# A change to a kernel

A Trainium2 kernel in raw Bass. Each change is traced through the code before it is run; then its result is given, and at the end why.

## The inputs

From the reference program:

~~~python
D_MODEL = 1024
BATCH = 1
SEQ = 128
DEPTH = 1
DEC_BATCH = 1
DEC_SEQ = 512
PAST_LEN = 128
GRID_W = 64
RMS_EPS = 1e-6
DN_HEADS = 8
DN_DK = 128
DN_DV = 128
DN_WK = DN_HEADS * DN_DK
DN_WV = DN_HEADS * DN_DV
DN_CONV = 3
DN_CHUNK = 64
NA_HEADS = 8
NA_HD = 64
NA_W = NA_HEADS * NA_HD
NA_KR = 8
NA_KC = 16
NA_QCB = 16
NA_SLAB = 32
NA_NCB = GRID_W // NA_QCB
FFN_HIDDEN = -(-8 * D_MODEL // (3 * 256)) * 256
OFF_Z = 2 * DN_WK + DN_WV
OFF_BETA = OFF_Z + DN_WV
OFF_A = OFF_BETA + 2 * DN_HEADS
OFF_NA = OFF_A + 2 * DN_HEADS
OFF_GATE = OFF_NA + 3 * NA_W
N_IN = OFF_GATE + 2 * D_MODEL
kernel_name = 'hybrid_deltanet_natten_dit_step'
_drawn_inputs = setup_inputs
def setup_inputs(seed: int = 0) -> dict:
    key = jax.random.key(seed)
    ks = jax.random.split(key, 26)
    f32 = jnp.float32
    D = D_MODEL
    def nrm(k, shape, s):
        return jax.random.normal(k, shape, f32) * s
    dt = jnp.exp(jax.random.uniform(ks[13], (DEPTH, 2, DN_HEADS), f32, math.log(1e-3), math.log(1e-1)))
    return {
        'x_prompt': nrm(ks[0], (BATCH, SEQ, D), 1.0),
        'x_sample': nrm(ks[1], (DEC_BATCH, DEC_SEQ, D), 1.0),
        'c': nrm(ks[2], (DEC_BATCH, D), 1.0),
        'cache_na_k': nrm(ks[3], (DEC_BATCH, DEPTH, PAST_LEN, NA_HEADS, NA_HD), 1.0),
        'cache_na_v': nrm(ks[4], (DEC_BATCH, DEPTH, PAST_LEN, NA_HEADS, NA_HD), 1.0),
        'state_dn': nrm(ks[5], (DEC_BATCH, DEPTH, 2, DN_HEADS, DN_DK, DN_DV), DN_DK ** -0.5),
        'c_ctx': nrm(ks[6], (D,), 1.0),
        'w_ada': nrm(ks[7], (DEPTH, D, 6 * D), 0.5 * D ** -0.5),
        'b_ada': nrm(ks[8], (DEPTH, 6 * D), 0.02),
        'norm1_g': 1.0 + nrm(ks[9], (DEPTH, D), 0.02),
        'w_in': nrm(ks[10], (DEPTH, D, N_IN), D ** -0.5),
        'dn_conv': nrm(ks[11], (DEPTH, DN_CONV, 2 * DN_WK + DN_WV), DN_CONV ** -0.5),
        'dn_a_log': jnp.log(jax.random.uniform(ks[12], (DEPTH, 2, DN_HEADS), f32, 1.0, 16.0)),
        'dn_dt_bias': dt + jnp.log(-jnp.expm1(-dt)),
        'dn_norm_g': 1.0 + nrm(ks[14], (DEPTH, DN_DV), 0.02),
        'w_pa': nrm(ks[15], (DEPTH, DN_WV, D), DN_WV ** -0.5),
        'na_qnorm_g': 1.0 + nrm(ks[16], (DEPTH, NA_HD), 0.02),
        'na_knorm_g': 1.0 + nrm(ks[17], (DEPTH, NA_HD), 0.02),
        'na_rpb': nrm(ks[18], (DEPTH, NA_HEADS, 2 * NA_KR - 1, 2 * NA_KC - 1), 0.1),
        'w_pb': nrm(ks[19], (DEPTH, NA_W, D), NA_W ** -0.5),
        'w_out': nrm(ks[20], (DEPTH, D, D), D ** -0.5),
        'norm2_g': 1.0 + nrm(ks[21], (DEPTH, D), 0.02),
        'ffn_w1': nrm(ks[22], (DEPTH, D, FFN_HIDDEN), D ** -0.5),
        'ffn_w3': nrm(ks[23], (DEPTH, D, FFN_HIDDEN), D ** -0.5),
        'ffn_w2': nrm(ks[24], (DEPTH, FFN_HIDDEN, D), FFN_HIDDEN ** -0.5),
    }
def setup_inputs(seed=0):
    import zlib
    import numpy as np
    out = dict(_drawn_inputs(seed))
    spreads = {}
    factors = {'cache_na_k': 5.32,
     'cache_na_v': 3.913,
     'state_dn': 6.653,
     'dn_norm_g': 26.873,
     'na_qnorm_g': 8.0,
     'na_knorm_g': 8.21,
     'na_rpb': 64.0,
     'norm2_g': 8.0}
    for name, (base, spread) in spreads.items():
        noise = np.random.default_rng([zlib.crc32(name.encode()), seed]).standard_normal(out[name].shape)
        drawn = base * np.exp(spread * noise) if base else spread * noise
        out[name] = jnp.asarray(drawn.astype(out[name].dtype))
    for name, factor in factors.items():
        out[name] = (out[name] * factor).astype(out[name].dtype)
    return out
~~~

## The kernel

This version passes the check below. Parts that the changes do not touch are left out, as marked.

~~~python
from contextlib import ExitStack
import numpy as np
import concourse.bass as bass
from concourse import mybir
F32 = mybir.dt.float32
ACT = mybir.ActivationFunctionType
ALU = mybir.AluOpType
AX = mybir.AxisListType
ds = bass.ds
P = 128
D = 1024
KD = D // P
CTX, LAT = 128, 512
TOK = LAT + CTX
NT = TOK // P
CT = LAT // P
EPS = 1e-6
H, DK = 8, 128
U = 2 * NT
OFF_Z = 3 * D
OFF_BETA = OFF_Z + D
OFF_NA = OFF_BETA + 4 * H
NA_H, NA_D = 8, 64
NA_W = NA_H * NA_D
OFF_GATE = OFF_NA + 3 * NA_W
FFN = 2816
KF = FFN // P
KP = NA_W // P
GRID_W, ROWS = 64, 8
KR, KC = 8, 16
# ... lines 31 to 55 left out
class Steps:
    def __init__(self, sem, names):
        self.sem, self.names, self.at = sem, names, {n: i + 1 for i, n in enumerate(names)}
        assert len(self.at) == len(names), names
        self.n, self.next = len(names), 0
    def done(self, ins, name):
        assert self.names[self.next % self.n] == name, (self.names[self.next % self.n], name)
        self.next += 1
        ins.then_inc(self.sem, 1)
    def value(self, turn, name):
        return (turn + 1) * self.n + self.at[name]
def wait_apart(e, passed, *waits):
    values = [value if isinstance(value, int) else e.to_reg(value) for _, value in waits]
    e.wait_ge(passed, 1)
    for (sem, _), value in zip(waits, values):
        e.wait_ge(sem, value)
# ... lines 72 to 82 left out
def act_steps():
    names = ["decay", "silu q", "silu k", "silu v", "square", "norm", "kq", "k rows", "L diag", "L pairs", "P5", "Y5", "P6", "Y6"]
    for s in range(NT):
        if s:
            names += [f"qs {s} {d}" for d in "fb"]
# ... lines 88 to 93 stand in the diff
    for n in (1, 2, 3, 4):
        names += [f"P{n}", f"X{n}", f"XT{n}"]
# ... lines 96 to 102 left out
UNITS = [(hh, c) for hh in range(2) for c in range(NT)]
NU = len(UNITS)
# ... lines 105 to 126 left out
def build(nc, A):
    top = ExitStack()
    with top:
        def sb(name, shape, stack=top):
            return stack.enter_context(nc.sbuf_tensor(name, shape, F32))
        def sem(name):
            return top.enter_context(nc.semaphore(name))
# ... lines 134 to 141 left out
        xT = sb("xT", [P, KD, TOK])
        hT = sb("hT", [P, KD, TOK])
        oT = sb("oT", [P, H, TOK])
# ... lines 145 to 150 stand in the diff
        w_in = A["w_in"][0].rearrange("(k p) n -> p k n", p=P)
# ... lines 152 to 157 left out
        vec_out = sem("vec_out")
# ... lines 159 to 179 left out
        strip = {k: sem(f"strip_{k}") for k in "qkvz"}
# ... lines 181 to 186 stand in the diff
        pe_dn = Steps(sem("pe_dn"), pe_steps())
# ... lines 188 to 200 stand in the diff
        nss_done = sem("nss_done")
# ... lines 202 to 207 left out
        pe_na = Steps(sem("pe_na"), pe_na_steps())
        act_na = Steps(sem("act_na"), act_na_steps())
# ... lines 210 to 219 stand in the diff
        sq2_done = sem("sq2_done")
# ... lines 221 to 227 left out
        pe_f1 = Steps(sem("pe_f1"), ["a0", "b0", "a1", "b1"])
        act_f1 = Steps(sem("act_f1"), ["a0", "a1"])
        dve_f1 = Steps(sem("dve_f1"), ["h0", "h1"])
        ld_f2 = [sem(f"ld_f2{i}") for i in range(2)]
        pe_f2 = Steps(sem("pe_f2"), ["m0", "m1", "turn 0", "turn 1"])
        dve_f2 = Steps(sem("dve_f2"), ["x0", "x1"])
        act_f2 = Steps(sem("act_f2"), ["y0", "y1"])
# ... lines 235 to 239 left out
        WA = sb("WA", [P, 4, KD, P], work)
        start = work.enter_context(ExitStack())
        xin = sb("xin", [P, NT, D], start)
        rows = sb("rows", [P, 2, P], start)
# ... lines 244 to 292 left out
        orm = sb("orm", [P, NT], dn)
# ... lines 294 to 300 stand in the diff
        nrms = sb("nrms", [P, 2, NT, NA_H], na)
        nrn = sb("nrn", [P, 2, NT, NA_H], na)
        ngain = sb("ngain", [P, 2, NA_D], na)
        ck = sb("ck", [P, NA_W], na)
        cv = sb("cv", [P, NA_W], na)
        win = sb("win", [P, CT, 3 * KC], na)
        bias = sb("bias", [P, 2, ROWS, 3 * KC], na)
# ... lines 308 to 321 left out
        na.close()
        work.close()
        late = top.enter_context(ExitStack())
        act = sb("act", [P, KF, TOK], late)
# ... lines 326 to 331 stand in the diff
        dg2 = sb("dg2", [P, NT, P], late)
        xo = sb("xo", [P, 2, TOK], late)
# ... lines 334 to 336 left out
        SEG = ((0, LAT), (LAT, CTX))
        def wide(w):
            return w[:, :, :, :].rearrange("p s k c -> p (s k c)").rearrange("p (k c) -> p k c", k=KD)
# ... lines 340 to 342 left out
        def _(e):
            e.dma_start(sq_c[:, :, :], A["squares"].rearrange("p (a b) -> p a b", a=6)).then_inc(ld_const, 16)
            e.dma_start(lv_c[:, :, :], A["levels"].rearrange("p (a b) -> p a b", b=32)).then_inc(ld_const, 16)
            e.dma_start(rows[0:48, 0, :], A["b_ada"][0].rearrange("(r c) -> r c", c=P)).then_inc(ld_vec, 16)
            e.dma_start(rows[48:56, 0, :], A["norm1_g"][0].rearrange("(r c) -> r c", c=P)).then_inc(ld_vec, 16)
            e.dma_start(rows[56:64, 0, :], A["norm2_g"][0].rearrange("(r c) -> r c", c=P)).then_inc(ld_vec, 16)
            e.dma_start(rows[64:65, 0, :], A["dn_norm_g"]).then_inc(ld_vec, 16)
            e.dma_start(rows[65:73, 0, :], A["c"][0].rearrange("(r c) -> r c", c=P)).then_inc(ld_vec, 16)
            e.dma_start(rows[73:81, 0, :], A["c_ctx"].rearrange("(r c) -> r c", c=P)).then_inc(ld_vec, 16)
            e.dma_start(rows[0:72, 1, :], A["dn_conv"][0].rearrange("t (r c) -> (t r) c", c=P)).then_inc(ld_vec, 16)
            for t in range(NT):
                src = A["x_sample"][0, t * P:(t + 1) * P, :] if t < CT else A["x_prompt"][0]
# ... lines 355 to 360 left out
            with e.Fori(1, 4) as i:
                for s in range(4):
                    if s % 2 == 0:
                        e.wait_ge(ada_mm, i * 2 + (s // 2 - 1))
                    e.dma_start(WA[:, s, :, :], w_ada[:, :, ds((i * 4 + s) * P, P)]).then_inc(ld_wa[s], 16)
            for kind in "qkv":
                off = "qkv".index(kind) * D
                e.dma_start(W[:, slot[kind], :, :], w_in[:, :, off:off + P]).then_inc(ld_w[kind], 16)
            def head(h, more):
                for d in range(2):
                    e.wait_ge(pe_dn.sem, pe_dn.value(h - 1, f"ks {NT - 1} b"))
                    e.wait_ge(dve_dn.sem, dve_dn.value(h - 1, f"S {NT - 2} b"))
                    e.dma_start(S[:, d, :], A["state_dn"][0, 0, d, ds(h, 1), :, :].rearrange("o k v -> k (o v)")).then_inc(ld_S, 16)
                e.wait_ge(strip["z"], h + 1)
                e.dma_start(W[:, slot["z"], :, :], w_in[:, :, ds(OFF_Z + h * P, P)]).then_inc(ld_w["z"], 16)
                if more:
                    for kind in "qkv":
                        off = "qkv".index(kind) * D
                        e.wait_ge(strip[kind], h + 1)
                        e.dma_start(W[:, slot[kind], :, :], w_in[:, :, ds(off + (h + 1) * P, P)]).then_inc(ld_w[kind], 16)
# ... lines 381 to 399 stand in the diff
            e.dma_start(rpb_dram[0:1, 32:32 + NA_H * RPB], A["na_rpb"][0].rearrange("h a b -> (h a b)").unsqueeze(0)).then_inc(rpb_pad, 16)
            e.wait_ge(rpb_pad, 48)
            shifted = rpb_dram[0:1, 31:32]
            shifted = bass.AP(shifted.tensor, shifted.offset, [[2 * KC - 1, NA_H * (2 * KR - 1)], [-1, KC], [1, 3 * KC]])
            e.dma_start(rpb_rows_dram[:, :].rearrange("c (r x) -> r c x", x=3 * KC), shifted).then_inc(rpb_rows, 16)
            e.wait_ge(dve_dn.sem, dve_dn.value(H - 1, "o out"))
# ... lines 406 to 419 stand in the diff
                    e.dma_start(bias[r * KC:(r + 1) * KC, hh, :, :], src.rearrange("c (r x) -> c r x", r=ROWS)).then_inc(ld_bias[hh], 16)
            for hh in range(2):
                bias_in(0, hh)
            e.wait_ge(proj_out, 3 * NT)
# ... lines 424 to 433 stand in the diff
            def pair(p, more):
                following = e.snap(p + 1) if more else None
                e.wait_ge(dve_na.sem, dve_na.value(p, "k rows"))
                e.dma_start(A["new_k"][0, 0].rearrange("t h d -> t (h d)")[:, ds(p * P, P)], krow_n[:, CT, :]).then_inc(st_k, 16)
                if more:
                    for hh in range(2):
                        e.wait_ge(pool_na.sem, pool_na.value(p, f"bias {hh}"))
                        bias_in(following, hh)
            with e.Fori(0, KP - 1) as p:
                pair(p, True)
# ... lines 444 to 456 stand in the diff
                e.dma_start(W[:, i, :, :], wo[:, :, (4 + i) * P:(5 + i) * P]).then_inc(ld_o[i], 16)
            f1 = [A[w][0].rearrange("(k p) n -> p k n", p=P) for w in ("ffn_w1", "ffn_w3")]
            f2 = A["ffn_w2"][0].rearrange("(k p) n -> p k n", p=P)
            def ffn_in(f, i):
                e.dma_start(W[:, i, :, :], f1[i % 2][:, :, ds((2 * f + i // 2) * P, P)]).then_inc(ld_f[i], 16)
# ... lines 462 to 486 left out
        def _(e):
# ... lines 488 to 532 left out
            def strip_mm(kind, k, h1):
                if k == 0:
                    e.wait_ge(ld_w[kind], h1 * 16)
                for b, (a, n) in enumerate(SEG):
                    m = e.matmul(ps[:, b, 0:n], W[:, slot[kind], k, :], hT[:, k, a:a + n], start=k == 0, stop=k == KD - 1, skip_group_check=True)
                if k == KD - 1:
                    m.then_inc(strip[kind], 1)
            e.wait_ge(vec_out, 1)
            for kind, before in (("q", None), ("k", "q"), ("v", "k")):
                if before:
# ... lines 543 to 563 stand in the diff
                for d in range(2):
                    e.matmul(ps[:, 2 + d, :], sq_c[:, (GT, LT)[d], :], gm[:, d * NT:d * NT + CT, :], start=True, stop=True)
# ... lines 566 to 572 stand in the diff
                wait(act_dn, "square")
                for w in range(2):
                    for t in range(NT):
                        m = e.matmul(ps[:, 7, 256 + w * NT + t:257 + w * NT + t], sqkq[:, t, w, :], sq_c[:, ONE, 0:1], start=True, stop=True, skip_group_check=True)
# ... lines 577 to 581 left out
                wait(act_dn, "silu v")
                for w in range(2):
                    for t in range(NT):
                        at = 1 + t * P + (t == CT)
                        src = kq[:, t, 0, :] if w == 0 else conv[:, 2, at:at + P]
# ... lines 587 to 607 stand in the diff
                    else:
                        wait(act_dn, "P5")
# ... lines 610 to 630 stand in the diff
                wait(pool_dn, "A")
# ... lines 632 to 660 left out
                filler(zfill, 99)
                wait(act_dn, f"v {NT - 1} f")
                for s in (0, 2):
                    for n in (s, s + 1):
# ... lines 665 to 672 stand in the diff
                wait(dve_dn, "o normed")
                for t in range(NT):
                    dst = ps[:, 2, t * P:(t + 1) * P] if t < CT else ps[:, 3, 0:P]
                    m = e.transpose(dst, osum[:, t, :], IDN)
                pe_dn.done(m, "turn o")
            with e.Fori(0, H - 1) as h:
                head(h, True)
# ... lines 680 to 695 stand in the diff
            def pair(p):
                def wait(steps, name, turn=p):
                    e.wait_ge(steps.sem, steps.value(turn, name))
                def score(i):
# ... lines 700 to 702 left out
                    if i >= 2:
                        wait(dve_na, f"max {i - 2}")
# ... lines 705 to 710 left out
                wait(dve_na, "k rows")
                wait(act_na, "T lat", p - 1)
                wait(dve_na, "T ctx", p - 1)
                wait(act_na, "out", p - 1)
# ... lines 715 to 725 left out
                for i, (hh, c) in enumerate(UNITS):
# ... lines 727 to 736 left out
                    wait(act_na, f"PT {i}")
# ... lines 738 to 744 left out
            def product(bank, w, k_n, x, wait_k=None):
                for k in range(k_n):
                    if wait_k:
                        e.wait_ge(wait_k, k + 1)
                    for b, (a, n) in enumerate(SEG):
                        m = e.matmul(ps[:, bank + b, 0:n], w[:, k, :], x[:, k, a:a + n], start=k == 0, stop=k == k_n - 1, skip_group_check=True)
# ... lines 751 to 765 stand in the diff
                    e.wait_ge(ld_o[i], j * 16 + 16)
                    e.wait_ge(dve_wo.sem, dve_wo.value(j - 1, f"x{i}"))
                    pe_wo.done(product(2 * i, W[:, i, :, :], KD, yT), f"o{i}")
# ... lines 769 to 777 left out
            e.sem_inc(pe_f1.sem, 4)
# ... lines 779 to 802 left out
        def _(e):
# ... lines 804 to 834 left out
            e.activation(sp[:, 1, :, :], sp[:, 2, :, :], ACT.Ln, bias=1.0).then_inc(ba_act, 1)
# ... lines 836 to 841 left out
            for n in range(6):
                kind, d = (EG, EG, EK, EK, GL, GL)[n], n % 2
                src = ps[:, 2, n * 40:(n + 1) * 40].rearrange("p (t h) -> p t h", h=H)
                m = e.activation(pu[:, :, kind, d, :].rearrange("p h t -> p t h"), src, ACT.Exp)
            m.then_inc(prm_done, 1)
            def raw_out(kind, h1):
                j = "qkv".index(kind)
# ... lines 849 to 857 stand in the diff
                    e.wait_ge(steps.sem, steps.value(turn, name))
# ... lines 859 to 894 left out
                for q in (2, 3):
                    m = e.activation(LNTd[q * 32:q * 32 + 32, :, q * 32:q * 32 + 32], LNT[q * 32:q * 32 + 32, :, q * 32:q * 32 + 32], ACT.Copy)
                act_dn.done(m, "L diag")
                for p, c, u in ((0, 32, 0), (64, 96, 0), (32, 0, NT), (96, 64, NT)):
# ... lines 899 to 915 stand in the diff
                        for d in range(2):
# ... lines 917 to 934 left out
                e.wait_ge(strip["z"], h + 2)
# ... lines 936 to 938 left out
                wait(pe_dn, "ada rows")
                wait(pe_dn, "ada", h - 1)
# ... lines 941 to 946 left out
                act_dn.done(e.activation(orm[:, :], oss[:, :], ACT.Sqrt, bias=epsc[:, 0:1], scale=1.0 / DK), "o norm")
# ... lines 948 to 953 stand in the diff
            e.wait_ge(dve_dn.sem, dve_dn.value(H - 1, "o out"))
            e.wait_ge(pe_dn.sem, pe_dn.value(H - 1, "turn o"))
            e.wait_ge(pool_dn.sem, pool_dn.value(H - 1, "A"))
            for j in range(3):
                for t in range(NT):
                    n = j * NT + t
                    e.wait_ge(proj_mm, n + 1)
                    e.activation(qkv[:, j, t, :], ps[:, n % 4, :], ACT.Copy).then_inc(proj_out, 1)
# ... lines 962 to 966 left out
                if j < 2:
                    e.wait_ge(nss_done, NT * (j + 1))
                    e.activation(nrms[:, j, :, :], nss[:, j, :, :], ACT.Sqrt, bias=epsc[:, 0:1], scale=1.0 / NA_D).then_inc(nrms_done, 1)
# ... lines 970 to 972 left out
            def pair(p):
                def wait(steps, name, turn=p):
                    e.wait_ge(steps.sem, steps.value(turn, name))
# ... lines 976 to 981 left out
                for i in range(NU + 1):
                    if i < NU:
                        _, _, (lo, hi) = key_tiles(UNITS[i][1])
                        wait(dve_na, f"-max {i}")
# ... lines 986 to 993 left out
                wait(pe_na, f"PV {NU - 1}")
# ... lines 995 to 999 left out
            e.wait_ge(act_na.sem, act_na.value(KP - 1, "out"))
            e.wait_ge(dve_na.sem, dve_na.value(KP - 1, f"P {NU - 1}"))
            e.wait_ge(st_v, 16)
# ... lines 1003 to 1015 stand in the diff
            e.wait_ge(ss2_mm, 1)
            e.activation(ss2[:, :], ps[:, 0, 0:NT], ACT.Sqrt, bias=epsc[:, 0:1], scale=1.0 / D).then_inc(rms2_done, 1)
# ... lines 1018 to 1022 left out
            e.sem_inc(act_f1.sem, 2)
# ... lines 1024 to 1029 left out
            e.sem_inc(act_f2.sem, 2)
# ... lines 1031 to 1041 left out
        def _(e):
# ... lines 1043 to 1092 left out
            def head(h, more):
                def wait(steps, name, turn=h):
                    e.wait_ge(steps.sem, steps.value(turn, name))
                def done(m, name):
                    dve_dn.done(m, name)
# ... lines 1098 to 1210 left out
                wait(act_dn, "silu z")
                oh = oT[:, ds(h, 1), :].rearrange("p o c -> p (o c)")
                e.scalar_tensor_tensor(oT[:, ds(h, 1), 0:LAT].rearrange("p o c -> p (o c)"), ps[:, 2, :], cols[:, DNG:DNG + 1], zs[:, 0:LAT], ALU.mult, ALU.mult)
                done(e.scalar_tensor_tensor(oT[:, ds(h, 1), LAT:TOK].rearrange("p o c -> p (o c)"), ps[:, 3, 0:CTX], cols[:, DNG:DNG + 1], zs[:, LAT:TOK], ALU.mult, ALU.mult), "o out")
# ... lines 1215 to 1224 stand in the diff
                    e.wait_ge(nsq_done, n + 1)
                    e.tensor_reduce(nss[:, j, t, :], nsq[:, n % 2, :].rearrange("p (h d) -> p h d", d=NA_D), AX.X, ALU.add).then_inc(nss_done, 1)
# ... lines 1227 to 1234 left out
            e.tensor_scalar(ngain[:, 0, :], ngain[:, 0, :], float(NA_D) ** -0.5, None, ALU.mult).then_inc(ngain_done, 1)
            e.wait_ge(ngain_done, 1)
            e.wait_ge(nrow_done, 2)
            e.sem_inc(dve_na.sem, dve_na.n)
            e.sem_inc(st_k, 16)
            def pair(p):
                def wait(steps, name, turn=p):
                    e.wait_ge(steps.sem, steps.value(turn, name))
                wait(pe_na, "turn", p - 1)
                for j, rows_ in enumerate((qrow, krow_n)):
# ... lines 1245 to 1248 left out
                    src = qkv[:, j, :, ds(p * P, P)].rearrange("p t (h d) -> p t h d", d=NA_D)
# ... lines 1250 to 1254 left out
                for i in range(NU + 1):
                    if i < NU:
                        hh, c = UNITS[i]
                        _, _, (lo, hi) = key_tiles(c)
                        wait_apart(e, ngain_done, (pe_na.sem, pe_na.value(p, f"score {i}")), (pool_na.sem, pool_na.value(p, f"bias {hh}")))
                        add = bm[:, hh, c if c < CT else 0, lo:hi]
                        m = e.tensor_tensor_reduce(Sx[:, i % 2, lo:hi], ps[:, i % 2, lo:hi], add, 1.0, -3.0e38, ALU.add, ALU.max, mx[:, i:i + 1])
                        dve_na.done(m, f"max {i}")
                        wait(dve_na, f"max {i}")
                        dve_na.done(e.tensor_scalar(nmx[:, i:i + 1], mx[:, i:i + 1], -1.0, None, ALU.mult), f"-max {i}")
                    if i:
                        _, _, (lo, hi) = key_tiles(UNITS[i - 1][1])
                        wait(act_na, f"exp {i - 1}")
                        dve_na.done(e.reciprocal(rs[:, i - 1:i], sm[:, i - 1:i]), f"1/sum {i - 1}")
                        wait(dve_na, f"1/sum {i - 1}")
# ... lines 1270 to 1273 left out
            e.tensor_tensor(mods[:, 16:48, :], mods[:, 16:48, :], cols[:, B_ADA + 16:B_ADA + 48].unsqueeze(2).to_broadcast([P, 32, 2]), ALU.add).then_inc(mods_done, 1)
            e.wait_ge(mods_done, 1)
# ... lines 1276 to 1291 stand in the diff
                    e.wait_ge(pe_wo.sem, pe_wo.value(j, f"o{i}"))
                    for b, (a, n) in enumerate(SEG):
                        x = xT[:, ds(j * 4 + i, 1), a:a + n].rearrange("p o c -> p (o c)")
                        gate = mods[:, ds(j * 4 + i + 16, 1), b]
# ... lines 1296 to 1300 left out
            e.tensor_tensor(dg2[:, :, :], IDN.unsqueeze(1).to_broadcast([P, NT, P]), rn2[:, :].unsqueeze(2).to_broadcast([P, NT, P]), ALU.mult).then_inc(dg2_done, 1)
            e.wait_ge(rstd2_mm, 1)
            e.wait_ge(dve_wo.sem, dve_wo.value(1, "x3"))
            for k in range(KD):
                e.tensor_tensor(hT[:, k, 0:LAT], xT[:, k, 0:LAT], ps[:, 6, :], ALU.mult)
                e.tensor_tensor(hT[:, k, LAT:TOK], xT[:, k, LAT:TOK], ps[:, 7, 0:CTX], ALU.mult).then_inc(xn2_done, 1)
            e.sem_inc(dve_f1.sem, 2)
# ... lines 1308 to 1316 left out
            with e.Fori(0, KD // 2) as n:
                for i in range(2):
                    e.wait_ge(pe_f2.sem, pe_f2.value(n, f"m{i}"))
                    e.wait_ge(pe_f2.sem, pe_f2.value(n - 1, f"turn {i}"))
                    for b, (a, w) in enumerate(SEG):
                        x = xT[:, ds(2 * n + i, 1), a:a + w].rearrange("p o c -> p (o c)")
                        gate = mods[:, ds(2 * n + i + 40, 1), b]
# ... lines 1324 to 1333 left out
                def wait(steps, name, turn=h):
                    e.wait_ge(steps.sem, steps.value(turn, name))
# ... lines 1336 to 1354 left out
            e.wait_ge(act_dn.sem, act_dn.value(H - 1, "ada"))
# ... lines 1356 to 1382 left out
def kernel(**inputs):
# ... lines 1384 to 1388 left out
    A = {n: nc.dram_tensor("in_" + n, a.shape, mybir.dt.from_np(a.dtype), kind="ExternalInput").ap() for n, a in arrays.items()}
    for name, shape in _OUTS:
        A[name] = nc.dram_tensor("out_" + name, shape, F32, kind="ExternalOutput").ap()
# ... lines 1392 to 1394 left out
~~~

## The check

Each version is built for the chip and then run in the instruction-level simulator with its race detector on. The run must end, and the outputs must be finite and agree with the reference within bounds. A version can fail by a data race, a semaphore race, a deadlock, NaN or inf, wrong values, a read of memory that it has not written, or a refusal by the build. The simulator fills memory that was never written with NaN and refuses most reads of bytes that still belong to an earlier tile.

## Change 1, to the kernel above

~~~diff
--- before.py
+++ after.py
@@ -88,6 +88,8 @@
         names += [f"v {s} {d}" for d in "fb"]
         names += [f"state {d}" for d in "fb"] if not s else []
     return names + ["silu z", "ada rows", "o square", "o norm", "ada"]
+NE = 4
+assert NE * (H - 1) * P == 3 * NA_W + 2 * D
 def dve_steps():
     names = ["prm", "taps", "conv q", "conv k", "conv v", "1/norm", "beta", "-beta", "v rows", "kv ctx", "L", "L diag"]
     names += ["P0", "X0", "XT0"]
@@ -145,6 +147,8 @@
         naT = sb("naT", [P, KP, TOK])
         W = sb("W", [P, 4, KD, P])
         ps = top.enter_context(nc.psum_tensor("ps", [P, 8, 512], F32))
+        WE = naT[:, 2:4, :].rearrange("p a c -> p (a c)")[:, 0:D].rearrange("p (k c) -> p k c", k=KD)
+        stage = naT[:, 0:2, :]
         IDN = sq_c[:, ID, :]
         ONES = sq_c[:, ONE, :]
         B_ADA, N1, N2, DNG, CONV = 0, 48, 56, 64, 65
@@ -181,6 +185,11 @@
         raw = {k: sem(f"raw_{k}") for k in "qkv"}
         conv_part = sem("conv_part")
         bk_part = sem("bk_part")
+        ld_e = sem("ld_e")
+        strip_e = sem("strip_e")
+        e_out = sem("e_out")
+        st_e = [sem(f"st_e{i}") for i in range(2)]
+        ext_dram = nc.dram_tensor("ext_dram", (NE * (H - 1), P, TOK), F32)
         ld_S = sem("ld_S")
         st_S = sem("st_S")
         slot = {"q": 0, "k": 1, "v": 2, "z": 3}
@@ -188,13 +197,12 @@
         act_dn = Steps(sem("act_dn"), act_steps())
         dve_dn = Steps(sem("dve_dn"), dve_steps())
         pool_dn = Steps(sem("pool_dn"), POOL_STEPS)
-        ld_nw = [sem(f"ld_nw{j}") for j in range(3)]
+        ld_fq = [sem(f"ld_fq{j}") for j in range(3)]
         ld_nc = sem("ld_nc")
         rpb_pad = sem("rpb_pad")
         rpb_rows = sem("rpb_rows")
         ld_bias = [sem(f"ld_bias{hh}") for hh in range(2)]
         zrow_done = sem("zrow_done")
-        hg_done = sem("hg_done")
         proj_mm = sem("proj_mm")
         proj_out = sem("proj_out")
         nsq_done = sem("nsq_done")
@@ -210,10 +218,11 @@
         dve_na = Steps(sem("dve_na"), dve_na_steps())
         pool_na = Steps(sem("pool_na"), ["bias 0", "bias 1"])
         ld_m = [sem(f"ld_m{i}") for i in range(4)]
+        ld_g = [sem(f"ld_g{i}") for i in range(2)]
         mods_done = sem("mods_done")
-        pe_mg = Steps(sem("pe_mg"), ["gA", "gB", "pA", "pB"])
-        act_mg = Steps(sem("act_mg"), ["gA", "gB"])
-        dve_mg = Steps(sem("dve_mg"), ["yA", "yB", "y"])
+        pe_mg = Steps(sem("pe_mg"), ["pA0", "pB0", "pA1", "pB1"])
+        act_mg = Steps(sem("act_mg"), ["g0", "g1"])
+        dve_mg = Steps(sem("dve_mg"), ["yA0", "yB0", "y0", "yA1", "yB1", "y1"])
         ld_o = [sem(f"ld_o{i}") for i in range(4)]
         pe_wo = Steps(sem("pe_wo"), [f"o{i}" for i in range(4)])
         dve_wo = Steps(sem("dve_wo"), [f"x{i}" for i in range(4)])
@@ -294,7 +303,9 @@
         orn = sb("orn", [P, NT], dn)
         dn.close()
         na = work.enter_context(ExitStack())
-        hG = sb("hG", [P, KD, CT, P], na)
+        fq = WA[:, :, :, :].rearrange("p s k c -> p (s k c)")[:, 0:KP * TOK].rearrange("p (s c) -> p s c", s=KP)
+        fk = W[:, :, :, :].rearrange("p s k c -> p (s k c)")[:, 0:KP * TOK].rearrange("p (s c) -> p s c", s=KP)
+        fv = sb("fv", [P, KP, TOK], na)
         qkv = sb("qkv", [P, 3, NT, NA_W], na)
         nsq = sb("nsq", [P, 2, NA_W], na)
         nss = sb("nss", [P, 2, NT, NA_H], na)
@@ -326,6 +337,9 @@
         yT = act[:, 0:KD, :]
         sg = sb("sg", [P, 2, TOK], late)
         pr = sb("pr", [P, 2, TOK], late)
+        gates = act[:, KD:KD + 4, :].rearrange("p (i g) c -> p i g c", i=2)
+        sgm = act[:, KD + 4:KD + 8, :].rearrange("p (i g) c -> p i g c", i=2)
+        prod = act[:, KD + 8:KD + 12, :].rearrange("p (i g) c -> p i g c", i=2)
         W2 = sb("W2", [P, 2, KF, P], late)
         ss2 = sb("ss2", [P, NT], late)
         rn2 = sb("rn2", [P, NT], late)
@@ -381,19 +395,32 @@
                 for s in range(4):
                     e.wait_ge(pe_dn.sem, pe_dn.value(h - 1, "ada rows"))
                     e.dma_start(WA[:, s, :, :], w_ada[:, :, ds((16 + h * 4 + s) * P, P)]).then_inc(ld_wa[s], 16)
+                def extra_in(j):
+                    e.wait_ge(strip_e, h * NE + (j + 1))
+                    e.dma_start(WE, w_in[:, :, ds(OFF_NA + (h * NE + j) * P, P)]).then_inc(ld_e, 16)
+                def extra_store(j):
+                    e.wait_ge(e_out, h * NE + (j + 2))
+                    e.dma_start(ext_dram[ds(h * NE + j, 1), :, :].rearrange("o p c -> p (o c)"), stage[:, j % 2, :]).then_inc(st_e[j % 2], 16)
+                if more:
+                    extra_in(0)
+                    for j in (1, 2, 3):
+                        extra_in(j)
+                        extra_store(j - 1)
                 for d in range(2):
                     e.wait_ge(act_dn.sem, act_dn.value(h, f"state {'fb'[d]}"))
                     e.dma_start(A["new_state"][0, 0, d, ds(h, 1), :, :].rearrange("o k v -> k (o v)"), Sc[:, d, :]).then_inc(st_S, 16)
+                if more:
+                    extra_store(3)
             e.wait_ge(ada_mm, 9)
             with e.Fori(0, H - 1) as h:
                 head(h, True)
             head(H - 1, False)
+            for i in range(2):
+                e.wait_ge(st_e[i], 16 * NE // 2 * (H - 1) + 16)
+            e.dma_start(fk, ext_dram[KP:2 * KP, :, :].rearrange("s p c -> p s c")).then_inc(ld_fq[1], 16)
+            e.wait_ge(pe_dn.sem, pe_dn.value(H - 1, "ada rows"))
+            e.dma_start(fq, ext_dram[0:KP, :, :].rearrange("s p c -> p s c")).then_inc(ld_fq[0], 16)
             e.wait_ge(st_S, 16 * 2 * H + 32)
-            na_w = w_in[:, :, OFF_NA:OFF_NA + 3 * NA_W]
-            e.wait_ge(pe_dn.sem, pe_dn.value(H - 1, "ada rows"))
-            e.dma_start(wide(WA), na_w[:, :, 0:NA_W]).then_inc(ld_nw[0], 16)
-            e.wait_ge(strip["z"], H + 1)
-            e.dma_start(wide(W), na_w[:, :, NA_W:2 * NA_W]).then_inc(ld_nw[1], 16)
             e.wait_ge(zrow_done, 1)
             e.dma_start(rpb_dram[0:1, 0:32], zrow[:, :]).then_inc(rpb_pad, 16)
             e.dma_start(rpb_dram[0:1, 32 + NA_H * RPB:], zrow[:, :]).then_inc(rpb_pad, 16)
@@ -406,14 +433,13 @@
             e.wait_ge(act_dn.sem, act_dn.value(H - 1, "ada"))
             e.wait_ge(pe_dn.sem, pe_dn.value(H - 1, "turn o"))
             e.wait_ge(pool_dn.sem, pool_dn.value(H - 1, "A"))
+            e.dma_start(fv[:, :, :], ext_dram[2 * KP:3 * KP, :, :].rearrange("s p c -> p s c")).then_inc(ld_fq[2], 16)
             e.dma_start(ck[:, :], A["cache_na_k"][0, 0].rearrange("t h d -> t (h d)")).then_inc(ld_nc, 16)
             e.dma_start(cv[:, :], A["cache_na_v"][0, 0].rearrange("t h d -> t (h d)")).then_inc(ld_nc, 16)
             e.dma_start(win[:, :, :], A["window"].rearrange("p (c x) -> p c x", c=CT)).then_inc(ld_nc, 16)
             e.dma_start(ngain[:, 0, :], A["na_qnorm_g"].partition_broadcast(P).rearrange("p o d -> p (o d)")).then_inc(ld_nc, 16)
             e.dma_start(ngain[:, 1, :], A["na_knorm_g"].partition_broadcast(P).rearrange("p o d -> p (o d)")).then_inc(ld_nc, 16)
             e.wait_ge(rpb_rows, 16)
-            e.wait_ge(proj_mm, NT)
-            e.dma_start(wide(WA), na_w[:, :, 2 * NA_W:3 * NA_W]).then_inc(ld_nw[2], 16)
             def bias_in(p, hh):
                 for r in range(ROWS):
                     src = rpb_rows_dram[:, ds(((2 * p + hh) * (2 * KR - 1) + KR - 1 - r) * 3 * KC, ROWS * 3 * KC)]
@@ -424,10 +450,10 @@
             e.dma_start(A["new_v"][0, 0].rearrange("t h d -> t (h d)"), qkv[:, 2, CT, :]).then_inc(st_v, 16)
             pa_w = A["w_pa"][0].rearrange("(k p) n -> p k n", p=P)
             pb_w = A["w_pb"][0].rearrange("(k p) n -> p k n", p=P)
-            merge_w = ((w_in, OFF_GATE, KD), (w_in, OFF_GATE + D, KD), (pa_w, 0, KD), (pb_w, 0, KP))
-            def merge_in(n, i):
-                w, off, k = merge_w[i]
-                e.dma_start(W[:, i, 0:k, :], w[:, :, ds(off + n * P, P)]).then_inc(ld_m[i], 16)
+            merge_w = ((pa_w, KD), (pb_w, KP)) * 2
+            def merge_in(f, i):
+                w, k = merge_w[i]
+                e.dma_start(W[:, i, 0:k, :], w[:, :, ds((2 * f + i // 2) * P, P)]).then_inc(ld_m[i], 16)
             e.wait_ge(proj_mm, 2 * NT)
             for i in range(4):
                 merge_in(0, i)
@@ -444,13 +470,25 @@
             pair(KP - 1, False)
             e.wait_ge(st_k, 16 * KP + 16)
             e.wait_ge(st_v, 16)
-            with e.Fori(1, KD) as n:
-                for i, name in enumerate(pe_mg.names):
-                    wait_apart(e, zrow_done, (pe_mg.sem, pe_mg.value(n - 1, name)))
-                    merge_in(n, i)
+            def gates_in(f, i):
+                for g in range(2):
+                    src = ext_dram[ds(3 * KP + g * KD + 2 * f + i, 1), :, :].rearrange("o p c -> p (o c)")
+                    e.dma_start(gates[:, i, g, :], src).then_inc(ld_g[i], 16)
+            e.wait_ge(act_na.sem, act_na.value(KP - 1, "out"))
+            e.wait_ge(dve_na.sem, dve_na.value(KP - 1, f"P {NU - 1}"))
+            e.wait_ge(pool_na.sem, pool_na.value(KP - 1, "bias 1"))
+            for i in range(2):
+                gates_in(0, i)
+            with e.Fori(1, KD // 2) as f:
+                for i in range(2):
+                    for n in (2 * i, 2 * i + 1):
+                        wait_apart(e, zrow_done, (pe_mg.sem, pe_mg.value(f - 1, pe_mg.names[n])))
+                        merge_in(f, n)
+                    wait_apart(e, zrow_done, (act_mg.sem, act_mg.value(f - 1, f"g{i}")))
+                    gates_in(f, i)
             wo = A["w_out"][0].rearrange("(k p) n -> p k n", p=P)
             for i, name in enumerate(pe_mg.names):
-                e.wait_ge(pe_mg.sem, pe_mg.value(KD - 1, name))
+                e.wait_ge(pe_mg.sem, pe_mg.value(KD // 2 - 1, name))
                 e.dma_start(W[:, i, :, :], wo[:, :, i * P:(i + 1) * P]).then_inc(ld_o[i], 16)
             for i in range(4):
                 e.wait_ge(pe_wo.sem, pe_wo.value(0, f"o{i}"))
@@ -543,21 +581,36 @@
                     e.wait_ge(raw[before], 1)
                 for k in range(KD):
                     strip_mm(kind, k, 1)
+            e.sem_inc(strip_e, 1)
             e.sem_inc(pe_dn.sem, pe_dn.n)
             def head(h, more):
                 def wait(steps, name, turn=h):
                     e.wait_ge(steps.sem, steps.value(turn, name))
-                fill = [("k", k) for k in range(KD)] + [("v", k) for k in range(KD)] if more else []
+                fill = [(kind, k) for kind in ("k", 1, "v", 2) for k in range(KD)] if more else []
                 zfill = [("z", k) for k in range(KD)]
                 def filler(queue, n=1):
                     for _ in range(min(n, len(queue))):
                         kind, k = queue.pop(0)
                         if k == 0:
                             if kind == "z" and not more:
-                                wait(act_dn, "silu z", h - 1)
+                                e.wait_ge(e_out, h * NE + 1)
+                            elif kind == "v":
+                                e.wait_ge(e_out, h * NE + 3)
+                            elif kind in ("k", "z"):
+                                e.wait_ge(e_out, h * NE + (2 if kind == "k" else 4))
                             else:
-                                e.wait_ge(raw[{"k": "q", "v": "k", "z": "v"}[kind]], h + 2)
-                        strip_mm(kind, k, h + 1 if kind == "z" else h + 2)
+                                e.wait_ge(raw[{1: "k", 2: "v"}[kind]], h + 2)
+                        if kind in (1, 2):
+                            extra_mm(kind, k)
+                        else:
+                            strip_mm(kind, k, h + 1 if kind == "z" else h + 2)
+                def extra_mm(j, k):
+                    if k == 0:
+                        e.wait_ge(ld_e, h * (16 * NE) + 16 * (j + 1))
+                    for b, (a, n) in enumerate(SEG):
+                        m = e.matmul(ps[:, b, 0:n], WE[:, k, :], hT[:, k, a:a + n], start=k == 0, stop=k == KD - 1, skip_group_check=True)
+                    if k == KD - 1:
+                        m.then_inc(strip_e, 1)
                 wait(pool_dn, "g mask")
                 wait(dve_dn, "o out", h - 1)
                 wait(act_dn, "ada", h - 1)
@@ -566,7 +619,7 @@
                     m = e.matmul(ps[:, 4, d * P:(d + 1) * P], sq_c[:, (GT, LT)[d], :], gm[:, d * NT + CT, :], start=True, stop=True, skip_group_check=True)
                 pe_dn.done(m, "dt")
                 if more:
-                    wait(act_dn, "silu z", h - 1)
+                    e.wait_ge(e_out, h * NE + 1)
                     e.wait_ge(raw["v"], h + 1)
                     for k in range(KD):
                         strip_mm("q", k, h + 2)
@@ -587,21 +640,24 @@
                         dst = ps[:, 2 + w, t * P:(t + 1) * P] if t < CT else ps[:, 4, w * P:(w + 1) * P]
                         m = e.transpose(dst, src, IDN)
                 pe_dn.done(m, "turn k v")
-                filler(fill, 3)
+                if more:
+                    e.wait_ge(raw["q"], h + 2)
+                    for k in range(KD):
+                        extra_mm(0, k)
                 wait(act_dn, "L diag")
                 wait(dve_dn, "L diag")
                 for u in range(U):
                     m = e.matmul(ps[:, 5, u * 32:(u + 1) * 32], LNTd[:, u, :], lv_c[:, 2 * len(LEVELS), :], start=True, stop=True, skip_group_check=True)
                 pe_dn.done(m, "P0")
                 for n in range(1, 6):
-                    filler(fill)
+                    filler(fill, (3, 2, 3)[(2 * n - 2) % 3])
                     wait(dve_dn, f"X{n - 1}")
                     if n == 5:
                         wait(act_dn, "L pairs")
                     for u in range(U):
                         m = e.matmul(ps[:, 5, u * 32:(u + 1) * 32], (LNTd if n < 5 else LNTp)[:, u, :], Xc[:, u, :], start=True, stop=True, skip_group_check=True)
                     pe_dn.done(m, f"P{n}")
-                    filler(fill)
+                    filler(fill, (3, 2, 3)[(2 * n - 1) % 3])
                     wait(dve_dn, f"XT{n - 1}")
                     if n < 5:
                         wait(dve_dn, f"P{n}")
@@ -610,21 +666,20 @@
                     for u in range(U):
                         m = e.matmul(ps[:, 6, u * 32:(u + 1) * 32], XTd[:, u, :], Pc[:, u, :], start=True, stop=True, skip_group_check=True)
                     pe_dn.done(m, f"Y{n}")
-                filler(fill)
+                filler(fill, 2)
                 wait_apart(e, vec_out, (act_dn.sem, act_dn.value(h, "Y5")), (dve_dn.sem, dve_dn.value(h, "Y5")))
                 for u in range(U):
                     lo, hi, d = (0, 64, 0) if u < NT else (64, 0, 1)
                     c = (u % NT) * 64
                     m = e.matmul(ps[hi:hi + 64, 5 + d, c:c + 64], LNT[lo:lo + 64, u, hi:hi + 64], X64[lo:lo + 64, u, :], start=True, stop=True, skip_group_check=True)
                 pe_dn.done(m, "P6")
-                filler(fill)
+                filler(fill, 3)
                 wait_apart(e, vec_out, (act_dn.sem, act_dn.value(h, "P6")), (dve_dn.sem, dve_dn.value(h, "P6")))
                 for u in range(U):
                     lo, hi, d = (0, 64, 0) if u < NT else (64, 0, 1)
                     c = (u % NT) * 64
                     m = e.matmul(ps[lo:lo + 64, 2 + d, c:c + 64], P6c[hi:hi + 64, u, :], XT[hi:hi + 64, u, hi:hi + 64], start=True, stop=True, skip_group_check=True)
                 pe_dn.done(m, "Y6")
-                filler(fill, 99)
                 wait(act_dn, "Y6")
                 wait(dve_dn, "Y6")
                 wait(pool_dn, "kd")
@@ -665,8 +720,11 @@
                         e.wait_ge(ld_wa[n], h * 16 + 80)
                     m = ada_rows(ps[0:2, 4, s * P:(s + 2) * P], s)
                 pe_dn.done(m, "ada rows")
-                wait(act_dn, "ada rows")
-                wait(dve_dn, f"o {NT - 1} b")
+                if more:
+                    wait(act_dn, "silu z")
+                    for k in range(KD):
+                        extra_mm(3, k)
+                wait_apart(e, vec_out, (act_dn.sem, act_dn.value(h, "ada rows")), (dve_dn.sem, dve_dn.value(h, f"o {NT - 1} b")))
                 for s in range(4):
                     m = e.transpose(ps[:, 7, 272 + 2 * s:274 + 2 * s], arow[0:2, s * P:(s + 1) * P], sq_c[0:2, ID, 0:2])
                 pe_dn.done(m, "ada")
@@ -680,16 +738,14 @@
             head(H - 1, False)
             e.wait_ge(act_dn.sem, act_dn.value(H - 1, "ada"))
             e.wait_ge(dve_dn.sem, dve_dn.value(H - 1, "o out"))
-            e.wait_ge(hg_done, 1)
             for j in range(3):
-                e.wait_ge(ld_nw[j], 16)
+                e.wait_ge(ld_fq[j], 16)
                 for t in range(NT):
                     n = j * NT + t
                     if n >= 4:
                         e.wait_ge(proj_out, n - 3)
-                    for k in range(KD):
-                        tokens = hG[:, k, t, :] if t < CT else hT[:, k, LAT:TOK]
-                        m = e.matmul(ps[:, n % 4, :], tokens, wide((WA, W, WA)[j])[:, k, :], start=k == 0, stop=k == KD - 1)
+                    for s in range(KP):
+                        m = e.transpose(ps[:, n % 4, s * P:(s + 1) * P], (fq, fk, fv)[j][:, s, t * P:(t + 1) * P], IDN)
                     m.then_inc(proj_mm, 1)
             e.wait_ge(proj_out, 3 * NT)
             e.sem_inc(pe_na.sem, pe_na.n)
@@ -751,15 +807,13 @@
                 return m
             e.wait_ge(act_na.sem, act_na.value(KP - 1, "out"))
             e.sem_inc(pe_mg.sem, pe_mg.n)
-            with e.Fori(0, KD) as n:
-                for i, (name, x, k_n) in enumerate((("gA", hT, KD), ("gB", hT, KD), ("pA", oT, KD), ("pB", naT, KP))):
-                    e.wait_ge(ld_m[i], n * 16 + 16)
-                    if i < 2:
-                        e.wait_ge(act_mg.sem, act_mg.value(n - 1, name))
-                    else:
-                        e.wait_ge(dve_mg.sem, dve_mg.value(n - 1, ("yA", "yB")[i - 2]))
+            with e.Fori(0, KD // 2) as f:
+                for i, name in enumerate(pe_mg.names):
+                    e.wait_ge(ld_m[i], f * 16 + 16)
+                    e.wait_ge(dve_mg.sem, dve_mg.value(f - 1, "y" + name[1:]))
+                    x, k_n = ((oT, KD), (naT, KP))[i % 2]
                     pe_mg.done(product(2 * i, W[:, i, :, :], k_n, x), name)
-            e.wait_ge(dve_mg.sem, dve_mg.value(KD - 1, "y"))
+            e.wait_ge(dve_mg.sem, dve_mg.value(KD // 2 - 1, "y1"))
             e.sem_inc(pe_wo.sem, 4)
             with e.Fori(0, 2) as j:
                 for i in range(4):
@@ -849,9 +903,18 @@
                 e.wait_ge(strip[kind], h1)
                 e.activation(raws[:, j, 1:1 + LAT], ps[:, 0, :], ACT.Copy)
                 e.activation(raws[:, j, 2 + LAT:2 + TOK], ps[:, 1, 0:CTX], ACT.Copy).then_inc(raw[kind], 1)
+            def extra_out(j, h):
+                e.wait_ge(strip_e, h * NE + (j + 2))
+                e.wait_ge(st_e[j % 2], h * (16 * NE // 2) + 16 * (j // 2) + 16)
+                blocks = ps[:, 0, :].rearrange("p (r b c) -> p b r c", r=ROWS, c=KC)
+                e.activation(stage[:, j % 2, 0:LAT].rearrange("p (b r c) -> p b r c", b=CT, c=KC), blocks, ACT.Copy)
+                e.activation(stage[:, j % 2, LAT:TOK], ps[:, 1, 0:CTX], ACT.Copy).then_inc(e_out, 1)
             e.wait_ge(zero_done, 2)
             for kind in "qkv":
                 raw_out(kind, 1)
+            for i in range(2):
+                e.sem_inc(st_e[i], 16)
+            e.sem_inc(e_out, 1)
             e.sem_inc(act_dn.sem, act_dn.n)
             def head(h, more):
                 def wait(steps, name, turn=h):
@@ -899,17 +962,20 @@
                     m = e.activation(LNTp[p:p + 32, u:u + NT, c:c + 32], LNT[p:p + 32, u:u + NT, c:c + 32], ACT.Copy)
                 act_dn.done(m, "L pairs")
                 if more:
+                    extra_out(0, h)
                     raw_out("k", h + 2)
+                    extra_out(1, h)
+                    raw_out("v", h + 2)
                 wait(pe_dn, "P5")
                 act_dn.done(e.activation(Pc[:, :, :], ps[:, 5, 0:U * 32].rearrange("p (u c) -> p u c", u=U), ACT.Copy), "P5")
                 wait(pe_dn, "Y5")
                 act_dn.done(e.activation(Yc[:, :, :], ps[:, 6, 0:U * 32].rearrange("p (u c) -> p u c", u=U), ACT.Copy), "Y5")
                 wait(pe_dn, "P6")
                 act_dn.done(e.activation(P6c[64:128, 0:NT, :], ps[64:128, 5, 0:NT * 64].rearrange("p (u c) -> p u c", u=NT), ACT.Copy), "P6")
+                if more:
+                    extra_out(2, h)
                 wait(pe_dn, "Y6")
                 act_dn.done(e.activation(XT[0:64, 0:NT, 64:128], ps[0:64, 2, 0:NT * 64].rearrange("p (u c) -> p u c", u=NT), ACT.Copy), "Y6")
-                if more:
-                    raw_out("v", h + 2)
                 for s in range(NT):
                     tile = ((CT, CT), (0, 3), (1, 2), (2, 1), (3, 0))[s]
                     if s:
@@ -948,6 +1014,8 @@
                 wait(pe_dn, "ada")
                 m = e.activation(mods[:, ds(16 + h * 4, 4), :], ps[:, 7, 272:280].rearrange("p (s c) -> p s c", s=4), ACT.Copy)
                 act_dn.done(m, "ada")
+                if more:
+                    extra_out(3, h)
             with e.Fori(0, H - 1) as h:
                 head(h, True)
             head(H - 1, False)
@@ -1003,13 +1071,15 @@
             e.wait_ge(st_k, 16 * KP + 16)
             e.wait_ge(pool_na.sem, pool_na.value(KP - 1, "bias 1"))
             e.sem_inc(act_mg.sem, 2)
-            with e.Fori(0, KD) as n:
-                for i, name in enumerate(("gA", "gB")):
-                    e.wait_ge(pe_mg.sem, pe_mg.value(n, name))
-                    e.wait_ge(dve_mg.sem, dve_mg.value(n - 1, ("yA", "yB")[i]))
-                    e.activation(sg[:, i, 0:LAT], ps[:, 2 * i, :], ACT.Sigmoid)
-                    act_mg.done(e.activation(sg[:, i, LAT:TOK], ps[:, 2 * i + 1, 0:CTX], ACT.Sigmoid), name)
-            e.wait_ge(pe_mg.sem, pe_mg.value(KD - 1, "gB"))
+            with e.Fori(0, KD // 2) as f:
+                for i in range(2):
+                    e.wait_ge(ld_g[i], f * 32 + 32)
+                    e.wait_ge(dve_mg.sem, dve_mg.value(f - 1, f"yB{i}"))
+                    for g in range(2):
+                        blocks = gates[:, i, g, 0:LAT].rearrange("p (b r c) -> p r b c", b=CT, c=KC)
+                        e.activation(sgm[:, i, g, 0:LAT].rearrange("p (r b c) -> p r b c", b=CT, c=KC), blocks, ACT.Sigmoid)
+                    act_mg.done(e.activation(sgm[:, i, :, LAT:TOK], gates[:, i, :, LAT:TOK], ACT.Sigmoid), f"g{i}")
+            e.wait_ge(pe_mg.sem, pe_mg.value(KD // 2 - 1, "pB1"))
             for n in range(KD):
                 e.wait_ge(dve_wo.sem, dve_wo.value(n // 4, f"x{n % 4}"))
                 e.activation(hT[:, n, :], xT[:, n, :], ACT.Square).then_inc(sq2_done, 1)
@@ -1215,10 +1285,6 @@
             with e.Fori(0, H - 1) as h:
                 head(h, True)
             head(H - 1, False)
-            for k in range(KD):
-                blocks = hT[:, k, 0:LAT].rearrange("p (r b c) -> p b r c", r=ROWS, c=KC)
-                m = e.tensor_copy(hG[:, k, :, :].rearrange("p b (r c) -> p b r c", c=KC), blocks)
-            m.then_inc(hg_done, 1)
             for j in range(2):
                 for t in range(NT):
                     n = j * NT + t
@@ -1276,16 +1342,19 @@
             e.scalar_tensor_tensor(gain2[:, :, :], mods[:, 32:40, :], 1.0, cols[:, N2:N2 + 8].unsqueeze(2).to_broadcast([P, KD, 2]), ALU.add, ALU.mult).then_inc(mods_done, 1)
             e.wait_ge(mods_done, 2)
             e.wait_ge(act_na.sem, act_na.value(KP - 1, "out"))
-            e.sem_inc(dve_mg.sem, 3)
-            with e.Fori(0, KD) as n:
-                e.wait_ge(dve_mg.sem, dve_mg.value(n - 1, "y"))
-                for i, (name, gate, proj) in enumerate((("yA", "gA", "pA"), ("yB", "gB", "pB"))):
-                    e.wait_ge(act_mg.sem, act_mg.value(n, gate))
-                    e.wait_ge(pe_mg.sem, pe_mg.value(n, proj))
-                    e.tensor_tensor(pr[:, i, 0:LAT], sg[:, i, 0:LAT], ps[:, 4 + 2 * i, :], ALU.mult)
-                    dve_mg.done(e.tensor_tensor(pr[:, i, LAT:TOK], sg[:, i, LAT:TOK], ps[:, 5 + 2 * i, 0:CTX], ALU.mult), name)
-                e.wait_ge(dve_mg.sem, dve_mg.value(n, "yB"))
-                dve_mg.done(e.tensor_tensor(yT[:, ds(n, 1), :].rearrange("p o c -> p (o c)"), pr[:, 0, :], pr[:, 1, :], ALU.add), "y")
+            e.sem_inc(dve_mg.sem, dve_mg.n)
+            with e.Fori(0, KD // 2) as f:
+                for i in range(2):
+                    e.wait_ge(act_mg.sem, act_mg.value(f, f"g{i}"))
+                    e.wait_ge(dve_mg.sem, dve_mg.value(f - 1, f"y{i}"))
+                    for g, mixer in enumerate("AB"):
+                        e.wait_ge(pe_mg.sem, pe_mg.value(f, f"p{mixer}{i}"))
+                        for b, (a, n) in enumerate(SEG):
+                            m = e.tensor_tensor(prod[:, i, g, a:a + n], sgm[:, i, g, a:a + n], ps[:, 4 * i + 2 * g + b, 0:n], ALU.mult)
+                        dve_mg.done(m, f"y{mixer}{i}")
+                    e.wait_ge(dve_mg.sem, dve_mg.value(f, f"yB{i}"))
+                    y = yT[:, ds(2 * f + i, 1), :].rearrange("p o c -> p (o c)")
+                    dve_mg.done(e.tensor_tensor(y, prod[:, i, 0, :], prod[:, i, 1, :], ALU.add), f"y{i}")
             e.sem_inc(dve_wo.sem, 4)
             with e.Fori(0, 2) as j:
                 for i in range(4):
~~~

### Trace

1. The diff in order.
- Constants: `NE = 4`, and an assert that 4*7*128 = 3584 = 1536 + 2048, which holds.
- Views in `naT`: `WE` (rows 2-3, 1024 of 1280 floats) and `stage` (rows 0-1).
- Semaphores `ld_e`, `strip_e`, `e_out`, `st_e[2]`, `ld_g[2]`; DRAM `ext_dram` (28,128,640); `ld_nw` becomes `ld_fq`; `hg_done` goes; the `mg` step lists change.
- `hG` is replaced by `fq` (in `WA`), `fk` (in `W`) and `fv`; `gates`, `sgm`, `prod` are views of `act`.
- Sync queue: extra weight loads, stores, f-loads, gate loads, merge loads in pairs.
- PE: extra products in banks 0-1, new filler counts, transposes instead of the projection, new merge loop.
- ACT: `extra_out`, `raw_out("v")` earlier, sigmoids from `gates`.
- DVE: `hG` copy removed, merge rewritten.

2. Strip indices. Columns start at `OFF_NA + (h * NE + j) * P`, h 0..6. Strips 0-3 are q, 4-7 k, 8-11 v, 12-19 gate A, 20-27 gate B. The loads `ext_dram[0:KP]`, `[KP:2 * KP]`, `[2 * KP:3 * KP]` and `3 * KP + g * KD + 2 * f + i` match; the last is 12+8+6+1 = 27. Closed.

3. Token order. `extra_out` reads (r b c) as b r c and writes (b r c), as the deleted `hG` copy did, so tile t holds block t and tile 4 the context. The gate sigmoid reads (b r c) as r b c and writes (r b c), back to natural order, which the old gates from `hT` had. ACT may read PSUM and write SBUF in fp32. Closed.

4. `strip_e`, `ld_e`, `WE`. PE starts `strip_e` at 1; extra j of head h brings it to 4h+j+2. `extra_in(j)` waits 4h+j+1, which is the previous extra's last matmul: h=0,j=0: 1; h=3,j=2: 15; h=6,j=3: 28. PE waits `ld_e` at 64h+16(j+1), the full count including this load, and only one load is in flight. `WE` is never overwritten while read.

5. `e_out`, `st_e`, `stage`. `e_out` starts at 1 and `extra_out(j,h)` makes it 4h+j+2; the store waits exactly that. `st_e` starts at 16; `extra_out(j,h)` waits 32h+16(j//2)+16. For h=0,j=2 that is 32, store 0 done; for h=1,j=0 it is 48, store 2 done. One store per semaphore is in flight. Can the ACT `sem_inc(st_e)` mix with a DMA's? The first store waits `e_out` 2, which ACT raises later, so no. The final wait is 16*2*7+16 = 240 = 16+14*16. Closed.

6. Banks 0-1 in a non-final head. q waits `e_out` 4h+1, so `extra_out(3,h-1)` has read. Extra 0 waits `raw["q"]`; k waits 4h+2; extra 1 waits `raw["k"]`; v waits 4h+3; extra 2 waits `raw["v"]`; z waits 4h+4; extra 3 waits "silu z". Each writer waits for the ACT read before it. In the last head z waits 29 = 4*6+3+2. The Trainium skill's PSUM page makes any two engines on one bank and quadrant collide, and this chain keeps PE and ACT apart.

7. Filler counts. The loop gives 3,2,3,3,2,3,3,2,3,3, totalling 27; then 2 and 3 make 32, the length of `fill`. The dropped `filler(fill, 99)` therefore loses nothing. `kind` 1 and 2 reach the dictionary, "k", "v", "z" the earlier branches.

8. Is there a cycle between PE and ACT? ACT order: L diag, L pairs, extra 0, raw k, extra 1, raw v, P5, Y5, P6, extra 2, Y6. Lines 895-899 show no wait between L diag and L pairs. PE finishes extra 0 before P0, then its first filler waits 4h+2, needing only ACT past L pairs. Item 8 (raw k) comes at n=2, after k is issued; item 16 at n=4, after extra 1. v ends at item 23, before P5 is issued; `raw["v"]` is waited just after P5, when ACT needs only `strip["v"]`. Extra 2 ends before PE waits for ACT's "P6". ACT then does `extra_out(2)` and waits Y6, which PE issues without it. No cycle.

9. Sync queue. Head h's loads before `extra_in(0)` wait only on head h-1 events, and `extra_store(3)` waits `extra_out(3)`. That needs extra 3 on PE, which needs "silu z" and `extra_in(3)`; the latter precedes `extra_store(2)` and the state stores on the queue. ACT's "silu z" precedes its wait for "ada rows". `extra_out(2)` needs store 0, issued after `extra_in(1)`; `extra_out(3)` needs store 1, issued after `extra_in(2)`. Closed.

10. `raw_out("v")` moved up: are head h's raw v values still being read? Its body holds no wait except `strip`. The step list puts "silu v" before L diag on ACT, and silu v consumes "conv v"; that wait is in left-out lines. `raw_out("k")` already stood here; v's convolution precedes DVE's "L" in `dve_steps`, so L diag, made from later data, comes after as well. Nothing shows a reader of raws beyond conv.

11. `fk` in `W`. It covers floats 0-2559: slots q, k and half of v; z begins at 3072. The last head runs no q, k or v product, and the 240 wait follows the last head-6 extra, hence all those reads. So dropping the `strip["z"]` wait is harmless. `merge_in(0, i)` comes after `proj_mm` 10, when `fk` has been transposed. `fq` follows PE's "ada rows" of the last head. `fv` lies over closed dn buffers and follows ACT "ada", DVE "o out", PE "turn o" and Pool "A" of head 7. All three loads come after both `st_e` waits, so DRAM is written first.

12. The transposes. Four fp32 [128,128] outputs fill one 2 KiB bank; ACT reads after `proj_mm`, and reuse waits `n - 3`. Transpose overwrites, so no accumulation matters. `naT` is next written in attention, after PE waited `ld_fq`, so `stage` and `WE` are dead. The removed `hG` copy leaves no reader, and its `hg_done` wait goes with it.

13. Do the other na tensors, moved down 6 KiB, meet a live dn byte? ACT's `qkv` writes wait DVE, PE and Pool; the loads have the waits above. The home of `zrow` and Pool's lines are left out; no printed line shows a conflict.

14. Gate memory. `act` has 22 rows; the views use 8-19. `gates` overlays attention memory; sync waits `st_k`, `st_v`, ACT "out", DVE's last "P", Pool "bias 1". ACT and DVE follow the same events. `ld_g[i]` takes two DMAs, and the wait is 32f+32, both complete; the next pair waits `g{i}` of f-1. `sgm` waits "yB{i}" of f-1, `prod` waits "y{i}".

15. Merge counts. `dve_mg` has six names, started at 6; the end is 6+24 = 30 = value(3,"y1"). Banks: `product(2 * i)` gives 0,2,4,6; DVE reads 4i+2g+b, the same. PE waits "yA0".."yB1" of f-1 before reuse. `W` slot i is freed by name i, for merge and w_out alike. `ld_m` waits 16f+16. Four trips cover eight output strips.

16. Memory shrinks in na and does not grow in late; semaphores grow by six net, against the 256 on the core, of which some are reserved. The total of semaphores and registers cannot be formed from the printed lines.

17. No fault follows from the printed lines. The riskiest new access is the reuse of banks 0-1 by and after the extra strips, closed by the `raw` waits, by `e.wait_ge(e_out, ...)` and by `wait(act_dn, "silu z")`. What remains is hidden: Pool's waits and the register count. The forecast is a pass.

Verdict before the run: it passes the check (chance of passing: 85 in 100).

### Result

The version passed the check.

## Why change 1 passed

A near version deadlocked:

~~~text
DeadlockException: Deadlock detected!
simulate(): machine quiescent with 8 timeline(s) still parked — deadlock:
  Core 0: PE waits for ACT, ACT waits for PE.
  The program has branches, so an instruction said to be still to come may never run.
  Core 0: PE is stuck at I-1005 (EventSemaphore, just before kernel.py:575): e_out (Sem148) is 0 and must be >= 1. ACT I-2881 (Activation, kernel.py:912) would add 1, but comes 23 instructions after I-2842, where ACT is stuck; 3 more instructions would add to it.
[cut]
~~~

From that version to this one:

~~~diff
--- before.py
+++ after.py
@@ -400,5 +400,5 @@
                     e.dma_start(WE, w_in[:, :, ds(OFF_NA + (h * NE + j) * P, P)]).then_inc(ld_e, 16)
                 def extra_store(j):
-                    e.wait_ge(e_out, h * NE + (j + 1))
+                    e.wait_ge(e_out, h * NE + (j + 2))
                     e.dma_start(ext_dram[ds(h * NE + j, 1), :, :].rearrange("o p c -> p (o c)"), stage[:, j % 2, :]).then_inc(st_e[j % 2], 16)
                 if more:
@@ -596,7 +596,7 @@
                                 e.wait_ge(e_out, h * NE + 1)
                             elif kind == "v":
-                                e.wait_ge(e_out, h * NE + 2)
+                                e.wait_ge(e_out, h * NE + 3)
                             elif kind in ("k", "z"):
-                                e.wait_ge(e_out, h * NE + (1 if kind == "k" else 3))
+                                e.wait_ge(e_out, h * NE + (2 if kind == "k" else 4))
                             else:
                                 e.wait_ge(raw[{1: "k", 2: "v"}[kind]], h + 2)
@@ -725,6 +725,5 @@
                     for k in range(KD):
                         extra_mm(3, k)
-                wait(act_dn, "ada rows")
-                wait(dve_dn, f"o {NT - 1} b")
+                wait_apart(e, vec_out, (act_dn.sem, act_dn.value(h, "ada rows")), (dve_dn.sem, dve_dn.value(h, f"o {NT - 1} b")))
                 for s in range(4):
                     m = e.transpose(ps[:, 7, 272 + 2 * s:274 + 2 * s], arow[0:2, s * P:(s + 1) * P], sq_c[0:2, ID, 0:2])
@@ -916,4 +915,5 @@
             for i in range(2):
                 e.sem_inc(st_e[i], 16)
+            e.sem_inc(e_out, 1)
             e.sem_inc(act_dn.sem, act_dn.n)
             def head(h, more):
@@ -1343,5 +1343,5 @@
             e.wait_ge(mods_done, 2)
             e.wait_ge(act_na.sem, act_na.value(KP - 1, "out"))
-            e.sem_inc(dve_mg.sem, 3)
+            e.sem_inc(dve_mg.sem, dve_mg.n)
             with e.Fori(0, KD // 2) as f:
                 for i in range(2):
~~~

The easiest place to break is the first product that each head puts in banks 0 and 1. PE waits `e.wait_ge(e_out, h * NE + 1)` before the "q" strip. At h = 0 that needs 1, but the first `extra_out` of head 0 waits on `strip_e`, which PE's extra 0 raises only after that strip. Only the seed `e.sem_inc(e_out, 1)` on ACT meets the wait.

The near version lacked that seed. Its message fits: PE is stuck with `e_out` at 0 and needing 1, and the first add it names is on ACT, 23 instructions after the point where ACT itself is stuck. The message does not name the wait; the "q" wait is likely, since it comes first in the code. The rule comes from the code: a wait is met only if an increment it does not itself hold back reaches its value.

With the seed, every `e_out` count shifts by one. The stores therefore wait `j + 2`, and the filler waits are 2, 3 and 4 above `h * NE`. `extra_out(j, h)` brings `e_out` to 4h + j + 2, so each bank reuse that waits on `e_out` follows the ACT copy before it. The last head's "z" needs 29, which is 1 + 28. Without the seed the total would stop at 28; that wait was not reached in the near run.

The trace in hindsight. The forecast was right. Step 5 decided it: `e_out` starts at 1 and reaches 4h+j+2. Step 6 put that against each bank 0-1 wait, up to 29 in the last head, and step 8 followed PE and ACT without finding a cycle. The counts recompute: 27 + 5 = 32 filler items, 240 for `st_e`, 30 for `dve_mg`.

Step 10 rested on left-out convolution lines, and steps 13 and 16 on unseen Pool lines and totals. The result shows the check met no fault there in the simulator; it does not settle the chip.

To carry over. When a cross-engine counter gates the reuse of a shared PSUM bank, check the first trip's wait against the seed and increments not behind it, then check that every other wait uses the same base.
